# A change to a kernel

A Trainium2 kernel in Tile. Each change is traced through the code before it is run; then its result is given, and at the end why.

## The inputs

From the reference program:

~~~python
D_MODEL = 1024
BATCH = 1
SEQ = 256
DEPTH = 2
CTX_LEN = 256
GRID_W = 64
CONV_DIM = 512
CONV_WIDTH = 31
LRU_DIM = 512
LRU_BLOCKS = 8
LRU_CONV = 4
LRU_C = 8.0
GDN_HEADS = 4
GDN_HEAD_DIM = 128
GDN_DIM = GDN_HEADS * GDN_HEAD_DIM
GDN_CONV = 4
GDN_CHUNK = 64
ATT_HEADS = 8
ATT_KV_HEADS = 2
ATT_HEAD_DIM = 64
ATT_DIM = ATT_HEADS * ATT_HEAD_DIM
ATT_KV_DIM = ATT_KV_HEADS * ATT_HEAD_DIM
ATT_WINDOW = 128
ATT_BLOCK = 128
ROPE_BASE = 10000.0
N_BRANCH = 4
D_FF = 2816
LN_EPS = 1e-5
NORM_EPS = 1e-6
DEEPNORM_ALPHA = (2 * DEPTH) ** 0.25
DEEPNORM_BETA = (8 * DEPTH) ** -0.25
IN_WIDTHS = (CONV_DIM, CONV_DIM, LRU_DIM, LRU_DIM, 3 * GDN_DIM, GDN_DIM, 2 * GDN_HEADS, 2 * GDN_HEADS, ATT_DIM, ATT_KV_DIM, ATT_KV_DIM, N_BRANCH * D_MODEL)
IN_TOTAL = sum(IN_WIDTHS)
kernel_name = 'hybrid_conv_lru_deltanet_swa_flow_block'
_first_inputs = setup_inputs
_narrow_inputs = setup_inputs
~~~

The reference program's inputs, by name, type and shape:

~~~text
x: float32 [1, 256, 1024]
c: float32 [1, 1024]
ctx: float32 [1, 256, 1024]
c_ctx: float32 [1024]
ada_w: float32 [2, 1024, 9216]
ada_b: float32 [2, 9216]
norm_g: float32 [2, 3, 1024]
norm_b: float32 [2, 3, 1024]
ffn_w_in: float32 [2, 2, 1024, 5632]
ffn_w_out: float32 [2, 2, 2816, 1024]
w_in: float32 [2, 1024, 8976]
conv_w: float32 [2, 31, 512]
conv_b: float32 [2, 512]
conv_norm_g: float32 [2, 512]
conv_norm_b: float32 [2, 512]
lru_conv_w: float32 [2, 2, 4, 512]
lru_conv_b: float32 [2, 2, 512]
lru_w_r: float32 [2, 2, 8, 64, 64]
lru_b_r: float32 [2, 2, 512]
lru_w_i: float32 [2, 2, 8, 64, 64]
lru_b_i: float32 [2, 2, 512]
lru_lam: float32 [2, 2, 512]
gdn_conv_w: float32 [2, 2, 4, 1536]
gdn_a_log: float32 [2, 2, 4]
gdn_dt_bias: float32 [2, 2, 4]
gdn_norm_g: float32 [2, 128]
att_sink: float32 [2, 8]
proj_conv: float32 [2, 512, 1024]
proj_lru: float32 [2, 512, 1024]
proj_gdn: float32 [2, 512, 1024]
proj_att: float32 [2, 512, 1024]
w_out: float32 [2, 1024, 1024]
~~~

## The kernel

This version passes the check below. Parts that the changes do not touch are left out, as marked.

~~~python
import math
from contextlib import ExitStack
import numpy as np
import concourse.bacc as bacc
import concourse.bass as bass
import concourse.tile as tile
from concourse import mybir
from concourse._compat import with_exitstack
from concourse.bass_utils import run_bass_kernel_spmd
F32 = mybir.dt.float32
F32R = mybir.dt.float32r
BF16 = mybir.dt.bfloat16
AF = mybir.ActivationFunctionType
ALU = mybir.AluOpType
P = 128
D = 1024
KD = D // P
# ... lines 18 to 21 left out
NORM_EPS = 1e-6
ALPHA = (2 * DEPTH) ** 0.25
F_SPLIT = ((0, 8), (8, 16), (16, 22))
DBG = None
Z_CA, Z_CG, Z_LX, Z_LG, Z_GQ, Z_GK, Z_GV, Z_GZ, Z_AQ, Z_AK, Z_AV, Z_GATE = (
    0, 4, 8, 12, 16, 20, 24, 28, 32, 36, 37, 38)
V_CW, V_CB, V_CG, V_CBB, V_LW, V_LB, V_BR, V_BI, V_LAM, V_GW, V_AL, V_DT, V_GN, V_SK, V_N = (
# ... lines 29 to 34 stand in the diff
        self.tc, self.nc, self.t, self.out = tc, tc.nc, t, out
        self.sb = ctx.enter_context(tc.tile_pool(name="sb", bufs=1))
        self.pp = ctx.enter_context(tc.tile_pool(name="pp", bufs=1, space=bass.MemoryType.PSUM))
        self.dr = ctx.enter_context(tc.tile_pool(name="dr", bufs=1, space=bass.MemoryType.DRAM))
        self.n_ck, self.lo = 0, "DDP"
# ... lines 40 to 46 stand in the diff
        return self.sb.tile([P, 512], dt, tag=tag, bufs=self.UNITS[tag], name=tag)
    def T(self, dt=F32):
        return self.unit("T", dt)
    def G(self, dt=F32):
        return self.unit("G", dt)
    def slot(self, tag, dt=F32, name=None):
        return self.sb.tile([P, 2048], dt, tag=tag, bufs=self.SLOTS[tag], name=name or tag)
    def F(self, dt=F32, name="F"):
        return self.slot("F", dt, name)
    def Y(self, dt=F32, name="Y"):
        return self.slot("Y", dt, name)
    def ps(self, tag="pm"):
        return self.pp.tile([P, 512], F32, tag=tag, bufs=self.BANKS[tag], name=tag)
    def small(self, n, name, bufs=4):
        return self.sb.tile([P, n], F32, tag="sm_" + name, bufs=bufs, name=name)
    def pair(self, src, tag, at=(None, None)):
        raw = self.slot(tag, name="raw")
        self.nc.sync.dma_start(raw.rearrange("p (a c) -> p a c", a=2), src.rearrange("a p c -> p a c"))
        return [self.chunk(None, at[a], raw[:, a * 1024:(a + 1) * 1024]) for a in range(2)]
    def chunk(self, src, at=None, raw=None):
        nc = self.nc
        pool_lo = self.lo[self.n_ck % len(self.lo)] == "P"
        self.n_ck += 1
# ... lines 70 to 84 stand in the diff
        eng = self.nc.gpsimd if pool_lo else self.nc.vector
        eng.tensor_sub(lo, src, hi.bitcast(F32))
    def consts(self):
        nc, sb = self.nc, self.sb
        self.ident = sb.tile([P, P], F32, name="ident")
        nc.scalar.dma_start(self.ident, self.t["ident"])
        self.identr = sb.tile([P, P], F32R, name="identr")
        nc.vector.tensor_copy(self.identr, self.ident)
        self.mhalf = sb.tile([P, 4], F32, name="mhalf")
        nc.vector.memset(self.mhalf, -0.5)
        self.modT = [sb.tile([P, 72, 2], F32, name=f"modT{l}") for l in range(DEPTH)]
        self.adab = sb.tile([P, DEPTH, 72], F32, name="adab")
        nc.scalar.dma_start(self.adab, self.t["adab"])
        self.xspill = self.dr.tile([2, P, 2048], F32, name="xspill")
    def load_c(self):
        nc = self.nc
        cb = self.sb.tile([P, 2, D], F32, tag="B", bufs=2, name="cb")
        for s in range(2):
            nc.scalar.dma_start(cb[:, s], self.t["cc"][s:s + 1].to_broadcast([P, D]))
# ... lines 104 to 106 left out
    def ada(self, l, j, kind):
        i0 = (3 * j + kind) * KD
        def step(k):
            self.ada_dot(l, i0 + k)
            if k == KD - 2:
                self.ada_end(l, i0, kind, KD)
        return [lambda k=k: step(k) for k in range(0, KD, 2)]
    def ada_dot(self, l, i):
        nc = self.nc
        w = self.Y(name="wa")
        w3 = w.rearrange("p (a c) -> p a c", a=2)
        nc.sync.dma_start(w3, self.t["adaw"][l, i:i + 2].rearrange("a p c -> p a c"))
        for a in range(2):
            for s in range(2):
                junk = self.sb.tile([P, D], BF16, tag="M", bufs=2, name="junk")
                nc.vector.scalar_tensor_tensor(junk, w3[:, a], 1.0, self.cb[:, s], op0=ALU.mult, op1=ALU.mult,
                                               accum_out=self.modT[l][:, i + a, s:s + 1])
    def ada_end(self, l, i0, kind, n):
# ... lines 125 to 128 left out
        if kind == 1:
            nc.vector.tensor_scalar(m, m, 1.0, None, op0=ALU.add)
    def gate_rows(self, l, j, w, streams):
        nc = self.nc
        g = self.sb.tile([P, 2, D], F32, tag="B", bufs=2, name="gate")
        i0 = (3 * j + 2) * KD
        for s in streams:
            for h in range(2):
                ps = self.ps("px")
                for k in range(4):
                    nc.tensor.matmul(ps[:, k * P:(k + 1) * P],
                                     self.modT[l][:, i0 + 4 * h + k, s:s + 1].to_broadcast([P, P]),
                                     self.ident, start=True, stop=True)
                nc.scalar.activation(g[:, s, h * 512:(h + 1) * 512], ps, AF.Copy, scale=w)
        self.gate = g
    def norm_rows(self, l, j):
        nc = self.nc
        self.ng = []
        for n in ("norm_g", "norm_b"):
            r = self.sb.tile([P, D], F32, tag="R", bufs=2, name=n)
            nc.scalar.dma_start(r, self.t[n][l, j:j + 1].to_broadcast([P, D]))
            self.ng.append(r)
    def rstd(self, var, eps, n=1, name="r"):
        nc = self.nc
        v = self.small(n, name + "v", 2)
        nc.vector.tensor_scalar(v, var, eps, None, op0=ALU.add)
# ... lines 155 to 157 left out
    def stats(self, halves, name):
        nc = self.nc
        st = self.small(12, name + "s", 2)
        for i, h in enumerate(halves):
            nc.vector.bn_stats(st[:, 6 * i:6 * i + 6], h)
        mv = self.small(2, name + "mv", 2)
        nc.vector.bn_aggr(mv, st[:, :6 * len(halves)])
        r = self.rstd(mv[:, 1:2], LN_EPS, name=name)
        nm = self.small(1, name + "nm", 2)
        nc.vector.tensor_scalar(nm, mv[:, 0:1], r, -1.0, op0=ALU.mult, op1=ALU.mult)
        return r, nm
    def norm(self, src, r, nm):
        o = []
        for h in src:
            n = self.T()
            self.nc.scalar.activation(n, h, AF.Identity, bias=nm, scale=r)
            o.append(n)
        return o
# ... lines 176 to 188 stand in the diff
        nc.vector.tensor_scalar(v, var[:, 0:1], var[:, 1:2], LN_EPS, op0=ALU.add, op1=ALU.add)
        nc.gpsimd.tensor_tensor(r, v, self.mhalf[:, :1], op=ALU.pow)
        return nm, r, junk
    def normed(self, t, sums):
        nc = self.nc
        x = self.xh(t)
        nm, r, n = self.centre(sums, x)
        b = self.small(1, "nb")
        nc.vector.tensor_scalar(b, nm, r, None, op0=ALU.mult)
        for h in range(2):
            nc.scalar.activation(n[h], x[h], AF.Identity, bias=b, scale=r)
        return n
    def modulate(self, l, j, t, sums, dst):
# ... lines 202 to 204 left out
        xn = self.normed(t, sums)
        tok = slice(t * P, (t + 1) * P)
        mt = self.modT[l]
        for h in range(2):
            ps = self.ps("pg")
            for k in range(4):
                nc.tensor.transpose(ps[:, k * P:(k + 1) * P], xn[h][:, k * P:(k + 1) * P], self.ident)
            hf = self.T()
            for k in range(4):
                i = 4 * h + k
                sh = mt[:, 3 * j * KD + i, s:s + 1]
                sc = mt[:, (3 * j + 1) * KD + i, s:s + 1]
                o, p = hf[:, k * P:(k + 1) * P], ps[:, k * P:(k + 1) * P]
                if k % 2:
                    nc.scalar.activation(o, p, AF.Identity, bias=sh, scale=sc)
                else:
                    nc.vector.tensor_scalar(o, p, sc, sh, op0=ALU.mult, op1=ALU.add)
            h3 = hf.rearrange("p (k c) -> p k c", k=4)
            self.split(hh[:, 4 * h:4 * h + 4, tok], hl[:, 4 * h:4 * h + 4, tok], h3)
    def new_h(self):
        return tuple(self.sb.tile([P, KD, 512], F32R, tag="H", bufs=2, name="h") for _ in range(2))
# ... lines 226 to 232 stand in the diff
            u2 = self.unit("M")
            nc.vector.scalar_tensor_tensor(u2, x[h], nm, self.ng[0][:, c], op0=ALU.add, op1=ALU.mult)
            nc.vector.scalar_tensor_tensor(x[h], u2, r, self.ng[1][:, c], op0=ALU.mult, op1=ALU.add,
                                           accum_out=out[:, h:h + 1])
        return out
    def mm3(self, ps, w, x, first, last):
        (wh, wl), (xh, xl) = w, x
        nc = self.nc
        nc.tensor.matmul(ps, wh, xh, start=first, stop=False)
# ... lines 242 to 248 stand in the diff
        oc = slice(o + c.start, o + c.stop)
        sg = self.G()
        nc.scalar.activation(sg[:, c], pg[:, c], AF.Silu)
        hf = self.G()
        nc.vector.tensor_mul(hf[:, c], sg[:, c], pu[:, c])
        self.split(hid[i // 4][0][:, oc], hid[i // 4][1][:, oc], hf[:, c])
    def down_mm(self, ps, hid, t, n, i, w):
        for k2 in range(2):
            o = (2 * i + k2) % 4 * 512 + t * P
            hk = tuple(x[:, o:o + P] for x in hid[(2 * i + k2) // 4])
            self.mm3(ps, hk, self.sub(w, k2, 512), i + k2 == 0, i == n - 1 and k2 == 1)
    def up_mm(self, ps, w, H, g, k):
        self.mm3(ps[:, g], self.sub(w, k), (H[0][:, k, g], H[1][:, k, g]), k == 0, k == KD - 1)
    def ffn(self, l, f, j, tiles, H, fill, after, start=False):
        lat = len(tiles) == 2
        c = slice(256, 512) if lat else slice(0, 512)
        groups = [c] if lat or start else [slice(0, 256), slice(256, 512)]
        fill = list(fill)
        n_f = 0
        self.lo = "D" if lat else "DDP"
        chunk = self.chunk
        def two(src, at=(None, None)):
            if lat:
                return self.pair(src, "Y", at)
            return [chunk(src[a], at[a]) for a in range(2)]
        for fi, (m0, m1) in enumerate(F_SPLIT):
            hid = []
            m = m0
            if fi == 0:
                nh = 2 if start else 3
                at = ((None, None), (None, "F" if lat else "Y"), ("B" if lat else "Y", "F"))
                ws = [two(self.t["f1"][l, f, 2 * (m0 + i):2 * (m0 + i) + 2], at[i]) for i in range(nh)]
                hid.append((self.F(F32R), self.F(F32R)))
                for g in groups:
                    if start:
                        pss = [[self.ps() for _ in range(2)], [self.ps(), self.ps("px")]]
                        for k in range(KD):
                            for i in range(nh):
                                for e in range(2):
                                    self.up_mm(pss[i][e], ws[i][e], H, g, k)
                        for i in range(nh):
                            self.hidden(hid, i, *pss[i], g)
                    else:
                        for i in range(nh):
                            pg = [self.ps() for _ in range(2)]
                            for e in range(2):
                                for k in range(KD):
                                    self.up_mm(pg[e], ws[i][e], H, g, k)
                            self.hidden(hid, i, *pg, g)
                m += nh
            for m in range(m, m1):
                w = two(self.t["f1"][l, f, 2 * m:2 * m + 2])
                pg = [self.ps() for _ in range(2)]
                for e in range(2):
                    for k in range(KD):
                        self.up_mm(pg[e], w[e], H, c, k)
                if (m - m0) % 4 == 0:
                    hid.append((self.F(F32R), self.F(F32R)))
                self.hidden(hid, m - m0, *pg, c)
# ... lines 308 to 313 left out
            src = [[self.t["f2"][l, f, dh, i] for i in range(m0 // 2, m1 // 2)] for dh in range(2)]
            if fi < len(F_SPLIT) - 1:
                for dh in range(2):
                    ps = {t: self.ps("px" if t == 3 else "pm") for t in tiles}
                    ws = []
                    for i in range(n):
                        if not i % 2:
                            i0 = m0 // 2 + i
                            ws += two(self.t["f2"][l, f, dh, i0:i0 + 2])
                        w = ws[i]
                        for t in tiles:
# ... lines 325 to 327 left out
                    for t in tiles:
                        self.resid(t, dh, ps[t], ALPHA if fi == 0 else 1.0)
            else:
                while fill:
                    fill.pop(0)()
                at = (("Y", "Y", "F"), (None, None, None))
                ws = [[chunk(src[dh][i], at=at[dh][i]) for i in range(n)] for dh in range(2)]
                for t in tiles:
                    sums = self.small(2, "sum")
                    for dh in range(2):
                        ps = self.ps()
                        for i in range(n):
                            self.down_mm(ps, hid, t, n, i, ws[dh][i])
                        self.resid(t, dh, ps, 1.0, sums)
                    after(t, sums)
    def resid(self, t, dh, ps, scale, sums=None):
        nc = self.nc
        x = self.xh(t)[dh]
        t1 = self.unit("M")
        nc.vector.tensor_mul(t1, ps, self.gate[:, 0 if t < 2 else 1, dh * 512:(dh + 1) * 512])
# ... lines 348 to 355 left out
    def z_mm(self, ps, w, H, c):
        for k in range(KD):
            self.mm3(ps[:, c], self.sub(w, k), (H[0][:, k, c], H[1][:, k, c]), k == 0, k == KD - 1)
    def z(self, l, i, H, c):
        if i in self.zw:
            return self.zw.pop(i)
        w = self.chunk(self.t["win"][l, i])
        ps = self.ps()
        self.z_mm(ps, w, H, c)
        return ps
    def z_head(self, l, H, idx):
        self.zw = {}
        ws = [self.chunk(self.t["win"][l, i], at="F" if n >= 3 else None) for n, i in enumerate(idx)]
# ... lines 369 to 373 left out
    def conv4(self, acc, src, w, bias=None):
# ... lines 375 to 386 left out
        V = nc.vector
# ... lines 388 to 390 left out
        nc.scalar.activation(e, a, AF.Exp, scale=-1.0)
        V.tensor_scalar(r, e, 2.0, None, op0=ALU.add)
# ... lines 393 to 398 left out
        V.scalar_tensor_tensor(q, q, 1.0, e, op0=ALU.add, op1=ALU.mult)
        V.tensor_scalar(a, z, 0.0, None, op0=ALU.max)
        V.scalar_tensor_tensor(q, q, 2.0, a, op0=ALU.mult, op1=ALU.add)
        return q
    def gdn_conv(self, l, H, last, ty, cv, after):
        nc = self.nc
        c = slice(256, 512) if last and ty == 0 else slice(0, 512)
        s0 = 1 if c.start else 0
        for h in range(4):
            ps = self.z(l, (Z_GQ, Z_GK, Z_GV)[ty] + h, H, c)
            v = ps.rearrange("p (s t) -> p s t", s=2)[:, s0:]
            for d in range(2):
                src = v if d == 0 else v[:, :, ::-1]
                acc = self.G()
                a3 = acc.rearrange("p (s t) -> p s t", s=2)[:, s0:]
# ... lines 414 to 422 left out
    def gdn_scalars(self, l, H):
        nc = self.nc
        V = nc.vector
        raw, hi, lo = self.G()[:, :P], self.G(F32R)[:, :P], self.G(F32R)[:, :P]
        nc.scalar.dma_start(raw, self.t["wab"][l])
        self.split(hi, lo, raw)
        ps = self.ps("pg")
# ... lines 430 to 433 left out
        pt = self.ps("pg")
# ... lines 435 to 442 left out
            pd = self.ps("pg")
# ... lines 444 to 466 left out
        V.tensor_scalar(be, be, 0.5, 0.5, op0=ALU.mult, op1=ALU.add)
        pg = self.ps("pg")
# ... lines 469 to 495 left out
        pr = self.ps("pg")
# ... lines 497 to 507 left out
        ps = self.ps("pg")
# ... lines 509 to 514 left out
    def gdn_keys(self, q, k, dec, q0):
        nc = self.nc
        V = nc.vector
# ... lines 518 to 546 left out
        v3 = lambda a: a.rearrange("p (d n) -> p d n", d=2)
# ... lines 548 to 554 left out
            pk = self.ps("pg")
# ... lines 556 to 592 left out
            pq = self.ps("pg")
# ... lines 594 to 599 left out
    def gdn_scan(self, last):
        nc = self.nc
        V = nc.vector
# ... lines 603 to 622 left out
            pw, pu = self.ps("pg"), self.ps("pg")
# ... lines 624 to 641 left out
        for n in range(N_CH):
# ... lines 643 to 647 left out
            if n:
                pa = self.ps("pg")
                for d in dirs:
                    for h in range(4):
                        hs = slice(32 * h, 32 * h + 32)
                        nc.tensor.matmul(pa[hs, d * P:(d + 1) * P], w[:, d, 3, i * P + 32 * h:i * P + 32 * h + 32],
                                         S(d, n)[:, h * P:(h + 1) * P], start=True, stop=True)
                for d in dirs:
                    vn[d] = self.small(P, "vn", 4)
                    V.scalar_tensor_tensor(vn[d], pa[:, d * P:(d + 1) * P], col(gs["nbp"], d, n), w[:, d, 1, c],
                                           op0=ALU.mult, op1=ALU.add)
            if n < N_CH - 1:
                pu = [None, None]
                for d in dirs:
                    kx = self.G()
# ... lines 663 to 669 left out
                    pu[d] = self.ps("pg")
# ... lines 671 to 678 left out
            if n >= q0:
                po = self.ps("pg")
                for d in dirs:
# ... lines 682 to 684 left out
                    if n == 0:
                        nc.scalar.activation(o[:, oc], pe, AF.Copy, scale=col(gs["rq"], d, n))
                    else:
# ... lines 688 to 690 left out
                        nc.scalar.activation(o[:, oc], pq, AF.Copy, scale=col(gs["eq"], d, n))
                        V.scalar_tensor_tensor(o[:, oc], pe, col(gs["rq"], d, n), o[:, oc], op0=ALU.mult, op1=ALU.add)
# ... lines 693 to 696 left out
    def gdn(self, l, H, last, extra, att):
        nc = self.nc
        V = nc.vector
        dr = lambda n, s: self.dr.tile(s, F32, tag=n, bufs=1, name=n)
        q0 = 8 if last else 0
        self.gc_t = self.sb.tile([P, 776], F32, tag="R", bufs=2, name="gcst")
        nc.sync.dma_start(self.gc_t, self.t["gcst"])
        self.capr = self.sb.tile([P, P], F32R, tag="capr", bufs=1, name="capr")
        nc.scalar.copy(self.capr, self.gcst("cap"))
        self.gsp = dr("gsp", [8, P, 2, 3, 256])
        self.asp, self.ospill = (dr(n, [8, P, 2, 256]) for n in ("asp", "ospill"))
        self.ascr = dr("ascr", [2, P, 2048])
        self.rscr = dr("rscr", [P, 1024])
        self.szspill = dr("szspill", [P, 4, 512])
        def one(h):
            if extra:
                extra.pop(0)()
        k, q = ([self.F(name="cv") for _ in range(2)] for _ in range(2))
        self.gdn_conv(l, H, last, 1, k, one)
        self.gdn_scalars(l, H)
        dec = [self.Y(name="dec") for _ in range(2)]
# ... lines 718 to 724 stand in the diff
            nc.sync.dma_start(self.gsp[j:, :, d, 2].rearrange("q p c -> p q c"),
                              q[d].rearrange("p (q c) -> p q c", q=8)[:, j:])
        keys = self.gdn_keys(q, k, dec, q0)
# ... lines 728 to 739 stand in the diff
            for d in range(2):
                pv = self.transposed(v[d], g)
                vs = self.G()
                if d:
                    V.tensor_copy(vs, pv)
# ... lines 745 to 754 stand in the diff
        tok = slice(go * P, (go + 1) * P)
        for x, d, g in ((o1, 1, (1 - go) if go < 2 else (5 - go)), (ot, 0, go)):
            nc.sync.dma_start(x.rearrange("p (q c) -> p q c", q=2),
                              self.ospill[2 * g:2 * g + 2, :, d].rearrange("q p c -> p q c"))
        nc.sync.dma_start(sz.rearrange("p (h t) -> p h t", h=4), self.szspill[:, :, tok])
        pj = self.ps("pg")
        for i in range(4):
            nc.tensor.matmul(pj[:, (3 - i) * P:(4 - i) * P], self.gcst("J"), o1[:, i * P:(i + 1) * P],
                             start=True, stop=True)
        V.tensor_add(ot, pj, ot)
        sq = self.small(4, "osq", 1)
        for i in range(4):
            nc.scalar.activation(pj[:, i * P:(i + 1) * P], ot[:, i * P:(i + 1) * P], AF.Square,
                                 accum_out=sq[:, i:i + 1])
        V.tensor_scalar(sq, sq, 1.0 / 128, 4 * NORM_EPS, op0=ALU.mult, op1=ALU.add)
        rr = self.small(4, "orr", 1)
        nc.gpsimd.tensor_tensor(rr, sq, self.mhalf[:, :4], op=ALU.pow)
        o3 = ot.rearrange("p (n e) -> p n e", n=4)
        V.tensor_mul(o3, o3, rr.unsqueeze(2).to_broadcast([P, 4, P]))
        pt = self.ps("pg")
        for i in range(4):
            nc.tensor.transpose(pt[:, i * P:(i + 1) * P], ot[:, i * P:(i + 1) * P], self.ident)
        p4 = pt.rearrange("p (n h t) -> p n h t", n=4, h=4)
        for h in range(4):
            y3 = o1[:, h * P:(h + 1) * P].rearrange("p (n t) -> p n t", n=4)
# ... lines 780 to 786 stand in the diff
        ps = self.z(l, Z_GZ + h, H, c)
        th = self.G()
        nc.scalar.activation(th[:, c], ps[:, c], AF.Tanh, scale=0.5)
        f = self.G()
        nc.vector.scalar_tensor_tensor(f[:, c], th[:, c], 1.0, ps[:, c], op0=ALU.add, op1=ALU.mult)
        nc.gpsimd.tensor_scalar(f[:, c], f[:, c], 0.5, 0.0, op0=ALU.mult, op1=ALU.add)
        nc.sync.dma_start(self.szspill[:, h, c], f[:, c])
    def lru_init(self):
        nc = self.nc
        V = nc.vector
        vec = self.vec
        nl = self.small(8, "nl", 1)
        V.tensor_scalar(nl, vec[:, V_LAM:V_LAM + 8], -1.0, None, op0=ALU.mult)
# ... lines 800 to 805 left out
        V.tensor_scalar(hb, vec[:, V_BR:V_BR + 16], 0.5, None, op0=ALU.mult)
        self.lc = dict(c2=c2, c4=c4, hb=hb, wk=[self.Y(name="lru") for _ in range(2)])
    def lru(self, l, H, last, i):
        nc = self.nc
        V = nc.vector
        vec = self.vec
        oc = slice(256, 512) if last else slice(0, 512)
        c2, c4, hb = self.lc["c2"], self.lc["c4"], self.lc["hb"]
        ps = self.z(l, Z_LX + i, H, slice(0, 512))
        xs = self.T()
        nc.scalar.copy(xs, ps)
        v = xs.rearrange("p (s t) -> p s t", s=2)
        pg = self.z(l, Z_LG + i, H, oc)
        w = self.T()
        nc.scalar.activation(w[:, oc], pg[:, oc], AF.Square)
        V.scalar_tensor_tensor(w[:, oc], w[:, oc], 0.044715, pg[:, oc], op0=ALU.mult, op1=ALU.mult)
        V.tensor_add(w[:, oc], w[:, oc], pg[:, oc])
        nc.scalar.activation(w[:, oc], w[:, oc], AF.Tanh, scale=math.sqrt(2 / math.pi))
        V.scalar_tensor_tensor(w[:, oc], w[:, oc], 1.0, pg[:, oc], op0=ALU.add, op1=ALU.mult)
        wl = self.T()
        nc.scalar.dma_start(wl, self.t["lruw"][l, i])
        A, B = self.lc["wk"]
        xc, tr, ti, u = A[:, :1024], A[:, 1024:], B[:, :1024], B[:, 1024:]
        for d in range(2):
            src = v if d == 0 else v[:, :, ::-1]
            j = d * 4 + i
            dc = slice(d * 512, (d + 1) * 512)
            cw = vec[:, V_LW + j * 4:V_LW + j * 4 + 4]
            x3 = xc[:, dc].rearrange("p (s t) -> p s t", s=2)
            nc.gpsimd.tensor_scalar(x3, src, cw[:, 3:4], vec[:, V_LB + j:V_LB + j + 1], op0=ALU.mult, op1=ALU.add)
            for q in range(3):
                V.scalar_tensor_tensor(x3[:, :, 3 - q:], src[:, :, :256 - 3 + q], cw[:, q:q + 1], x3[:, :, 3 - q:],
                                       op0=ALU.mult, op1=ALU.add)
            pr, pi = self.ps("px"), self.ps("px")
            nc.tensor.matmul(pr, wl[:, (2 * d) * P:(2 * d + 1) * P], xc[:, dc], start=True, stop=True)
            nc.tensor.matmul(pi, wl[:, (2 * d + 1) * P:(2 * d + 2) * P], xc[:, dc], start=True, stop=True)
            nc.scalar.activation(tr[:, dc], pr, AF.Tanh, scale=0.5, bias=hb[:, j:j + 1])
            nc.scalar.activation(ti[:, dc], pi, AF.Tanh, scale=0.5, bias=hb[:, 8 + j:9 + j])
            nc.scalar.activation(u[:, dc], tr[:, dc], AF.Tanh, scale=c2[:, j:j + 1], bias=c2[:, j:j + 1])
            nc.scalar.activation(tr[:, dc], tr[:, dc], AF.Exp, scale=c4[:, j:j + 1], bias=c4[:, j:j + 1])
        nc.scalar.activation(u, u, AF.Sqrt, scale=-1.0)
        V.scalar_tensor_tensor(xc, ti, 1.0, xc, op0=ALU.add, op1=ALU.mult)
        V.scalar_tensor_tensor(u, tr, 1.0, u, op0=ALU.add, op1=ALU.mult)
        nc.gpsimd.tensor_mul(u, u, xc)
        for d in range(2):
            dc = slice(d * 512, (d + 1) * 512)
            V.tensor_tensor_scan(ti[:, dc], tr[:, dc], u[:, dc], 0.0, ALU.mult, ALU.add)
        hs = xc[:, :512]
        r3 = lambda a: a.rearrange("p (s t) -> p s t", s=2)[:, (1 if last else 0):]
        nc.gpsimd.tensor_add(r3(hs), r3(ti[:, :512]), r3(ti[:, 512:])[:, :, ::-1])
        V.scalar_tensor_tensor(w[:, oc], w[:, oc], 0.25, hs[:, oc], op0=ALU.mult, op1=ALU.mult)
        nc.sync.dma_start(self.ysp[1][:, i, oc], w[:, oc])
    def conv_init(self):
        V = self.nc.vector
        vec = self.vec
        cw = vec[:, V_CW:V_CW + 124]
# ... lines 862 to 906 stand in the diff
                nc.tensor.transpose(pt[:, i * P:(i + 1) * P], n[:, i * P:(i + 1) * P], self.ident)
            v = self.T()
            v3 = v.rearrange("p (i t) -> p i t", i=4)
            V.tensor_mul(v3, pt.rearrange("p (i t) -> p i t", i=4), g4)
# ... lines 911 to 917 stand in the diff
        full = slice(0, 512)
        c = slice(256, 512) if last else full
        S = {"pr": []}
        def load():
            ac = self.sb.tile([P, 898], F32, tag="R", bufs=2, name="acst")
            nc.sync.dma_start(ac, self.t["acst"])
            S["ac"] = ac
        def rope(ps, c, f):
            rot, cos, sin = S["ac"][:, 0:128], S["ac"][:, 128:384], S["ac"][:, 384:640]
            nc.scalar.copy(f[:, c], ps[:, c])
            pr = self.ps("px")
            nc.tensor.matmul(pr[:, :256], rot, f[:, 256:], start=True, stop=True)
            a = self.T()
# ... lines 931 to 933 left out
        def k():
            load()
            S["kv"] = self.slot("B", name="kv")
# ... lines 937 to 941 left out
            for i in range(2):
                kk = u[i]
                V.tensor_scalar(kk, kf, S["ac"][:, 896 + i:897 + i], None, op0=ALU.mult)
                S["kz"].append(kk)
        def v():
            pv = self.z(l, Z_AV, H, full)
            vf = self.T()
            nc.scalar.copy(vf, pv)
            pt = self.ps("px")
            for t in range(4):
                nc.tensor.transpose(pt[:, t * P:(t + 1) * P], vf[:, t * P:(t + 1) * P], self.ident)
            nc.scalar.copy(S["vt"], pt)
        def q(g):
            if g == 0:
                S["q"] = self.slot("B", name="q")
# ... lines 957 to 964 left out
    def att_scores(self, S, t, g):
        nc = self.nc
        V = nc.vector
        sk = self.vec[:, V_SK:V_SK + 8].rearrange("p (k g) -> p g k", k=2)[:, g]
# ... lines 969 to 972 left out
        ps = [self.ps("px") for _ in range(w // 256)]
        if t < 2:
            ps = [ps[0][:, :w], ps[0][:, w:]]
        for kv in range(2):
            nc.tensor.matmul(ps[kv], q, S["kz"][kv][:, :w], start=True, stop=t < 2)
            if t >= 2:
                o = 5 - t
                nc.tensor.matmul(ps[kv][:, o * P:(o + 1) * P], self.ident, band[t - 2], start=False, stop=True)
            V.reduce_max(mx[:, kv:kv + 1], ps[kv], axis=mybir.AxisListType.X)
        V.scalar_tensor_tensor(mx, mx, 0.125, sk, op0=ALU.mult, op1=ALU.max)
        V.tensor_sub(es, sk, mx)
        V.tensor_scalar(mx, mx, -1.0, None, op0=ALU.mult)
        pr = [self.T() for _ in range(w // 256)]
        if t < 2:
            pr = [pr[0][:, :w], pr[0][:, w:]]
        for kv in range(2):
            nc.scalar.activation(pr[kv], ps[kv], AF.Exp, scale=0.125, bias=mx[:, kv:kv + 1],
# ... lines 990 to 993 left out
        S["pr"].append((pr, den))
    def att_values(self, S, t, g):
        nc = self.nc
        V = nc.vector
# ... lines 998 to 1000 left out
        if g == 0:
            S["ya"] = self.T()
        pt = [self.ps("px") for _ in range(w // 256)]
        if t < 2:
            pt = [pt[0][:, :w], pt[0][:, w:]]
        for kv in range(2):
            for kt in range(nk):
                nc.tensor.transpose(pt[kv][:, kt * P:(kt + 1) * P], pr[kv][:, kt * P:(kt + 1) * P], self.ident)
            nc.scalar.copy(pr[kv], pt[kv])
# ... lines 1010 to 1017 left out
                     po[:, :P].rearrange("p (k e) -> p k e", k=2), den.unsqueeze(2).to_broadcast([P, 2, 64]))
        if g == 3:
            pt = self.ps("px")
            for e in range(4):
                nc.tensor.transpose(pt[:, e * P:(e + 1) * P], S["ya"][:, e * P:(e + 1) * P], self.ident)
            yt = self.T()
# ... lines 1024 to 1030 stand in the diff
            o = slice(i * 512 + c.start, i * 512 + c.stop)
            self.split(y[0][:, o], y[1][:, o], v[:, c])
        for e in range(2):
            self.dbg(f"y{self.l}_{('conv', 'lru', 'gdn', 'att')[b]}_{e}",
                     y[e].bitcast(F32).rearrange("p (g t) -> p g t", g=4)[:, :, c])
        return y
    def merge(self, l, b, y, H, last, first, i2):
        nc = self.nc
        c = slice(256, 512) if last else slice(0, 512)
# ... lines 1040 to 1050 stand in the diff
                th = self.unit("M")
                nc.scalar.activation(th[:, c], pg[:, c], AF.Tanh, scale=0.5)
                ps = self.ps("pg" if b in (0, 2) else "pm")
                for k in range(4):
                    o = k * 512
                    self.mm3(ps[:, c], self.sub(w, 4 * m + k),
                             tuple(a[:, o + c.start:o + c.stop] for a in y), k == 0, k == 3)
                dst = self.mrg[i // 4][:, (i % 4) * 512 + c.start:(i % 4) * 512 + c.stop]
                if first:
                    nc.vector.scalar_tensor_tensor(dst, th[:, c], 1.0, ps[:, c], op0=ALU.add, op1=ALU.mult)
                else:
                    nc.vector.scalar_tensor_tensor(th[:, c], th[:, c], 1.0, ps[:, c], op0=ALU.add, op1=ALU.mult)
                    nc.gpsimd.tensor_add(dst, dst, th[:, c])
    def mixer(self, l, H, last, after):
        nc = self.nc
        tiles = (2, 3) if last else (0, 1, 2, 3)
        c = slice(256, 512) if last else slice(0, 512)
        self.vec = self.sb.tile([P, V_N], F32, tag="vec", bufs=1, name="vec")
        nc.scalar.dma_start(self.vec, self.t["vec"][l])
        self.l = l
        self.ysp = [self.dr.tile([P, 4, 512], F32, tag=f"ysp{b}", bufs=1, name="ysp") for b in range(4)]
        for s in range(2):
            if not (last and s == 0):
                nc.sync.dma_start(self.xspill[s], self.x[s])
# ... lines 1075 to 1080 stand in the diff
        self.lo = "DP"
        self.lru(l, H, last, 0)
        y = self.y_split(3, c)
        for i in range(4):
            self.merge(l, 3, y, H, last, True, i)
# ... lines 1086 to 1107 stand in the diff
                self.x[s] = self.Y(name="x")
# ... lines 1109 to 1124 stand in the diff
            self.mm3(ps, tuple(a[:, k, t * P:(t + 1) * P] for a in mh), self.sub(w, k2, 512), k == 0, k == KD - 1)
    def run(self):
        nc = self.nc
        self.consts()
        self.x = [self.Y(name="x") for _ in range(2)]
        for s in range(2):
            nc.sync.dma_start(self.x[s], self.t["xall"][s])
        self.load_c()
        H = self.new_h()
        for k in range(0, KD, 2):
            for kind in (1, 0):
                self.ada_dot(0, kind * KD + k)
                self.ada_end(0, kind * KD + k, kind, 2)
        for t in range(4):
            sums = self.small(2, "sum")
            for h, x in enumerate(self.xh(t)):
                junk = self.T()
                nc.scalar.activation(junk, x, AF.Identity, accum_out=sums[:, h:h + 1])
            self.modulate(0, 0, t, sums, H)
        def boundary(l, j):
            box = {}
            def after(t, sums):
                sums = self.post_norm(t, sums)
                if "H" not in box:
                    box["H"] = self.new_h()
                self.modulate(l, j, t, sums, box["H"])
            return box, after
        every = (0, 1, 2, 3)
        for l in range(DEPTH):
# ... lines 1154 to 1163 left out
            if not last:
# ... lines 1165 to 1168 left out
                for s in range(2):
                    self.dbg(f"xc{l}_{s}", self.x[s])
                H = box["H"]
            else:
                def fin(t, sums):
                    self.post_norm(t, sums)
# ... lines 1175 to 1182 left out
def tables():
# ... lines 1184 to 1188 left out
    parts = [same & (i % 32 == 31 - j % 32), same, same & (i <= j), cap, i % 32 == j % 32, i % 32 == 31 - j % 32,
             hm, hm]
    o["gcst"] = np.concatenate([x.astype(np.float32) for x in parts], 1)
# ... lines 1192 to 1207 left out
def lay(a):
    c = np.ascontiguousarray
    L = DEPTH
# ... lines 1211 to 1238 left out
    pt = lambda v, n: v.reshape(L, n, P).transpose(0, 2, 1)
    hd = lambda v: np.repeat(v.transpose(0, 2, 1), 32, 1)
    bc = lambda v: np.repeat(v[:, None], P, 1)
    vec = [
# ... lines 1243 to 1264 left out
~~~

## The check

Each version is built for the chip and then run in the instruction-level simulator with its race detector on. The run must end, and the outputs must be finite and agree with the reference within bounds. A version can fail by a data race, a semaphore race, a deadlock, NaN or inf, wrong values, a read of memory that it has not written, or a refusal by the build. The simulator fills memory that was never written with NaN and refuses most reads of bytes that still belong to an earlier tile. Tile gives a tile its slot at its first write; tiles of one tag take their slots in the order in which the code first writes them, while other ready work may be reordered; a deadlock over slots is found when the kernel is built. The race detector takes semaphore waits and drains, with what follows from them, as order. Queue order serves between TensorE's matmuls and transposes, except in the row-tile case below; on another engine it does not order a compute instruction's write after an earlier compute instruction's read, whatever the distance. It also counts as data races, when nothing orders them, two engines on one PSUM bank and 32-partition quadrant, reads included; two matmuls from different row tiles of one tiling mode into one bank and quadrant; and two Pool instructions in which different Q7 cores both read or both write the same 16 partitions, the cores being counted from each operand's start partition. A wait on an engine's compute instruction covers its earlier compute instructions. Most reads of SBUF or PSUM bytes last written under another tensor's name are refused, padding included.

## Change 1, to the kernel above

~~~diff
--- before.py
+++ after.py
@@ -29,6 +29,8 @@
     0, 124, 128, 132, 136, 168, 176, 184, 192, 200, 296, 298, 300, 301, 309)
 NEG = -1e30
 N_CH = 16
+LOW = 20000
+CONV_AT = ((1, 5, 7, 9), (0, 1, 5, 8))
 KEYS = (2, 2, 2, 2, 8, 2, 2, 1)
 class Net:
     def __init__(self, ctx, tc, t, out):
@@ -40,7 +42,7 @@
     def dbg(self, name, ap):
         if DBG is not None:
             DBG(self.nc, name, ap)
-    UNITS = {"T": 8, "G": 8, "M": 2}
+    UNITS = {"T": 6, "G": 8, "M": 2, "C": 2}
     SLOTS = {"F": 5, "Y": 4, "B": 2}
     BANKS = {"pm": 3, "pg": 3, "px": 2}
     def unit(self, tag, dt=F32):
@@ -70,15 +72,23 @@
         if raw is None:
             raw = self.sb.tile([P, 1024], F32, tag="wr", bufs=2, name="wr")
             nc.sync.dma_start(raw, src)
-        if at:
-            w = self.slot(at, F32R, name="w" + at)
-            hi, lo = w[:, :1024], w[:, 1024:]
+        elif isinstance(raw, str):
+            raw = self.slot(raw, name="raw")[:, :1024]
+            nc.sync.dma_start(raw, src)
+        if at == "G":
+            hi, lo = ([self.G(F32R) for _ in range(2)] for _ in range(2))
+            parts = [(hi[k], lo[k], raw[:, k * 512:(k + 1) * 512]) for k in range(2)]
         else:
-            hi = self.sb.tile([P, 1024], F32R, tag="wh", bufs=3, name="wh")
-            lo = self.sb.tile([P, 1024], F32R, tag="wl", bufs=3, name="wl")
-        nc.scalar.copy(hi, raw)
-        eng = nc.gpsimd if pool_lo else nc.vector
-        eng.tensor_sub(lo, raw, hi.bitcast(F32))
+            if at:
+                w = self.slot(at, F32R, name="w" + at)
+                hi, lo = w[:, :1024], w[:, 1024:]
+            else:
+                hi = self.sb.tile([P, 1024], F32R, tag="wh", bufs=3, name="wh")
+                lo = self.sb.tile([P, 1024], F32R, tag="wl", bufs=3, name="wl")
+            parts = [(hi, lo, raw)]
+        for h, l, r in parts:
+            nc.scalar.copy(h, r)
+            (nc.gpsimd if pool_lo else nc.vector).tensor_sub(l, r, h.bitcast(F32))
         return hi, lo
     def split(self, hi, lo, src, pool_lo=True):
         self.nc.scalar.copy(hi, src)
@@ -176,13 +186,14 @@
     def xh(self, t):
         b = self.x[t // 2]
         return [b[:, (t % 2) * D + h * 512:(t % 2) * D + (h + 1) * 512] for h in range(2)]
-    def centre(self, sums, halves):
+    def centre(self, sums, halves, unit=None):
         nc = self.nc
         nm, ns = self.small(1, "nm"), self.small(1, "ns")
         nc.vector.tensor_scalar(ns, sums[:, 0:1], sums[:, 1:2], -1.0 / (32 * D), op0=ALU.add, op1=ALU.mult)
         nc.vector.tensor_scalar(nm, sums[:, 0:1], sums[:, 1:2], -1.0 / D, op0=ALU.add, op1=ALU.mult)
         var = self.small(2, "var")
-        junk = [self.T(), self.T()]
+        unit = unit or self.T
+        junk = [unit(), unit()]
         for h, x in enumerate(halves):
             nc.scalar.activation(junk[h], x, AF.Square, bias=ns, scale=1.0 / 32, accum_out=var[:, h:h + 1])
         v, r = self.small(1, "v"), self.small(1, "r")
@@ -226,7 +237,7 @@
     def post_norm(self, t, sums):
         nc = self.nc
         x = self.xh(t)
-        nm, r, u = self.centre(sums, x)
+        nm, r, u = self.centre(sums, x, self.G)
         out = self.small(2, "sum")
         for h in range(2):
             c = slice(h * 512, (h + 1) * 512)
@@ -242,7 +253,7 @@
         nc.tensor.matmul(ps, wh, xl, start=False, stop=False)
         nc.tensor.matmul(ps, wl, xh, start=False, stop=last)
     def sub(self, w, k, n=P):
-        return tuple(x[:, k * n:(k + 1) * n] for x in w)
+        return tuple(x[k] if isinstance(x, list) else x[:, k * n:(k + 1) * n] for x in w)
     def hidden(self, hid, i, pg, pu, c):
         nc = self.nc
         o = (i % 4) * 512
@@ -718,7 +729,11 @@
         for g in range(4):
             for d in range(2):
                 self.gdn_decay(d, g, dec[d][:, g * 512:(g + 1) * 512])
+        place = CONV_AT[l]
+        conv = lambda k: [self.conv(l, H, last, i) for i in range(4) if place[i] == k]
+        conv(0)
         self.gdn_conv(l, H, last, 0, q, one)
+        conv(1)
         v = [self.F(name="cv"), self.Y(name="cv")]
         for d in range(2):
             j = 4 if last else 0
@@ -728,12 +743,14 @@
         def more(h):
             for _ in range(KEYS[h]):
                 next(keys, None)
+            conv(2 + h)
         self.gdn_conv(l, H, last, 2, v, more)
         for h in range(4):
             for _ in range(KEYS[4 + h]):
                 next(keys, None)
             self.gdn_z(l, H, last, h)
             att(h)
+            conv(6 + h)
         for _ in keys:
             pass
         for g in range(4):
@@ -745,10 +762,14 @@
                 else:
                     nc.scalar.copy(vs, pv)
                 self.to_scan(1, g, d, vs)
+        conv(10)
         self.gdn_scan(last)
-        for go in ((2, 3) if last else range(4)):
-            self.gdn_out(go)
-    def gdn_out(self, go):
+    def y_part(self, y, tok, v):
+        h, l = (a.rearrange("p (i t) -> p i t", i=4)[:, :, tok] for a in y)
+        self.split(h, l, v, pool_lo=False)
+    def new_y(self):
+        return self.Y(F32R, "y"), self.Y(F32R, "y")
+    def gdn_out(self, go, y):
         nc = self.nc
         V = nc.vector
         o1, ot, sz = self.G(), self.G(), self.G()
@@ -780,7 +801,7 @@
             V.scalar_tensor_tensor(y3, p4[:, :, h], self.vec[:, V_GN:V_GN + 1],
                                    sz[:, h * P:(h + 1) * P].rearrange("p (n t) -> p n t", n=4),
                                    op0=ALU.mult, op1=ALU.mult)
-        nc.sync.dma_start(self.ysp[2][:, :, tok], o1.rearrange("p (h t) -> p h t", h=4))
+        self.y_part(y, tok, o1.rearrange("p (h t) -> p h t", h=4))
     def gdn_z(self, l, H, last, h):
         nc = self.nc
         c = slice(256, 512) if last else slice(0, 512)
@@ -862,45 +883,50 @@
         V.tensor_scalar(cw, cw, 0.5, None, op0=ALU.mult)
         cg = vec[:, V_CG:V_CG + 8]
         V.tensor_scalar(cg, cg, 0.5, None, op0=ALU.mult)
-        self.cc = dict(cw=cw, cg=cg, accs=[])
+        self.cc = dict(cw=cw, cg=cg)
+        self.cspill = self.dr.tile([P, 4, 512], F32, tag="cspill", bufs=1, name="cspill")
     def conv(self, l, H, last, i):
         nc = self.nc
         V = nc.vector
         vec = self.vec
         s0 = 1 if last else 0
         c = slice(256 * s0, 512)
+        n = c.stop - c.start
         cw = self.cc["cw"]
-        if True:
-            pg = self.z(l, Z_CG + i, H, c)
-            u = self.T()
-            nc.scalar.activation(u[:, c], pg[:, c], AF.Tanh, scale=0.5)
-            pa = self.z(l, Z_CA + i, H, c)
-            V.scalar_tensor_tensor(u[:, c], u[:, c], 1.0, pa[:, c], op0=ALU.add, op1=ALU.mult)
-            acc = self.T()
-            w = lambda j: cw[:, i * 31 + j:i * 31 + j + 1]
-            nc.scalar.activation(acc[:, c], u[:, c], AF.Identity, scale=w(15), bias=vec[:, V_CB + i:V_CB + i + 1])
-            u3, a3 = (x.rearrange("p (s t) -> p s t", s=2)[:, s0:] for x in (u, acc))
-            for j in range(31):
-                d = j - 15
-                if d == 0:
-                    continue
-                o, x = (a3[:, :, :256 - d], u3[:, :, d:]) if d > 0 else (a3[:, :, -d:], u3[:, :, :256 + d])
-                V.scalar_tensor_tensor(o, x, w(j), o, op0=ALU.mult, op1=ALU.add)
-            self.cc["accs"].append(acc)
-    def conv_norm(self, last):
+        u = self.unit("C")
+        u, acc = (u[:, :256], u[:, 256:]) if last else (u, self.unit("C"))
+        pg = self.z(l, Z_CG + i, H, c)
+        nc.scalar.activation(u, pg[:, c], AF.Tanh, scale=0.5)
+        pa = self.z(l, Z_CA + i, H, c)
+        V.scalar_tensor_tensor(u, u, 1.0, pa[:, c], op0=ALU.add, op1=ALU.mult)
+        w = lambda j: cw[:, i * 31 + j:i * 31 + j + 1]
+        nc.scalar.activation(acc, u, AF.Identity, scale=w(15), bias=vec[:, V_CB + i:V_CB + i + 1])
+        u3, a3 = (x.rearrange("p (s t) -> p s t", t=256) for x in (u, acc))
+        p0 = self.tc.cur_priority
+        self.tc.cur_priority = p0 + LOW
+        for j in range(31):
+            d = j - 15
+            if d == 0:
+                continue
+            o, x = (a3[:, :, :256 - d], u3[:, :, d:]) if d > 0 else (a3[:, :, -d:], u3[:, :, :256 + d])
+            V.scalar_tensor_tensor(o, x, w(j), o, op0=ALU.mult, op1=ALU.add)
+        nc.sync.dma_start(self.cspill[:, i, c], acc)
+        self.tc.cur_priority = p0
+    def conv_norm(self, last, y):
         nc = self.nc
         V = nc.vector
         s0 = 1 if last else 0
-        cg, accs = self.cc["cg"], self.cc["accs"]
+        cg = self.cc["cg"]
         g4 = cg[:, :4].unsqueeze(2).to_broadcast([P, 4, P])
         b4 = cg[:, 4:].unsqueeze(2).to_broadcast([P, 4, P])
         for t in range(2 * s0, 4):
             tok = slice(t * P, (t + 1) * P)
+            n = self.T()
+            nc.sync.dma_start(n.rearrange("p (i t) -> p i t", i=4), self.cspill[:, :, tok])
             pt = self.ps("px")
             for i in range(4):
-                nc.tensor.transpose(pt[:, i * P:(i + 1) * P], accs[i][:, tok], self.ident)
+                nc.tensor.transpose(pt[:, i * P:(i + 1) * P], n[:, i * P:(i + 1) * P], self.ident)
             r, nm = self.stats([pt], "b")
-            n = self.T()
             nc.scalar.activation(n, pt, AF.Identity, scale=r, bias=nm)
             pt = self.ps("px")
             for i in range(4):
@@ -911,7 +937,7 @@
             V.tensor_add(v3, v3, b4)
             nc.scalar.activation(n, v, AF.Tanh)
             V.scalar_tensor_tensor(v, n, 1.0, v, op0=ALU.add, op1=ALU.mult)
-            nc.sync.dma_start(self.ysp[0][:, :, tok], v3)
+            self.y_part(y, tok, v3)
     def att_z(self, l, H, last):
         nc = self.nc
         V = nc.vector
@@ -1024,7 +1050,7 @@
             nc.scalar.copy(yt, pt)
             nc.sync.dma_start(self.ysp[3][:, :, t * P:(t + 1) * P], yt.rearrange("p (g t) -> p g t", g=4))
     def y_split(self, b, c):
-        y = (self.Y(F32R, "y"), self.Y(F32R, "y"))
+        y = self.new_y()
         for i in range(4):
             v = self.T()
             self.nc.sync.dma_start(v[:, c], self.ysp[b][:, i, c])
@@ -1040,11 +1066,11 @@
         if True:
             w = self.chunk(self.t["prj"][l, b, i2])
             if last and b in (0, 2):
-                i = Z_GATE + 8 * b + 2 * i2
-                gw = self.pair(self.t["win"][l, i:i + 2], "F")
                 for m in range(2):
-                    self.zw[i + m] = self.ps()
-                    self.z_mm(self.zw[i + m], gw[m], H, c)
+                    i = Z_GATE + 8 * b + 2 * i2 + m
+                    gw = self.chunk(self.t["win"][l, i], raw="F" if m else None)
+                    self.zw[i] = self.ps()
+                    self.z_mm(self.zw[i], gw, H, c)
             for m in range(2):
                 i = 2 * i2 + m
                 pg = self.z(l, Z_GATE + 8 * b + i, H, c)
@@ -1075,6 +1101,7 @@
         self.z_head(l, H, [Z_GK + h for h in range(4)] + [Z_AK if last else Z_GQ])
         S, extra = self.att_z(l, H, last)
         self.lo = "P"
+        self.conv_init()
         self.gdn(l, H, last, extra, lambda t: self.att(S, t) if t in tiles else None)
         self.lru_init()
         self.mrg = [self.sb.tile([P, 2048], F32, tag="B", bufs=2, name="mrg") for _ in range(2)]
@@ -1086,22 +1113,37 @@
             if i < 3:
                 self.lru(l, H, last, i + 1)
         y = self.y_split(1, c)
-        self.conv_init()
         for i in range(4):
-            self.conv(l, H, last, i)
             self.merge(l, 1, y, H, last, False, i)
         self.lo = "D" if last else "DP"
-        y = self.y_split(2, c)
+        yc = self.new_y()
+        self.conv_norm(last, yc)
+        yg = self.new_y()
+        for t in tiles:
+            self.gdn_out(t, yg)
+        if last:
+            mh = [a.rearrange("p (k t) -> p k t", k=KD) for a in (self.F(F32R), self.F(F32R))]
+            spots = ("F", "F", "G", "G", "Y", None, None, None)
+        else:
+            spots = ("F", "F", "F", "F", "F", "G", "G", None)
+        ws = {}
+        def fetch(n0, n1):
+            for n in range(n0, n1):
+                ws[n] = self.chunk(self.t["wo"][l, n // 4, n % 4], at=spots[n])
         for i in range(4):
-            self.merge(l, 2, y, H, last, False, i)
-        self.conv_norm(last)
-        y = self.y_split(0, c)
+            self.merge(l, 0, yc, H, last, False, i)
+            if i < 2:
+                fetch(2 * i, 2 * i + 2)
         for i in range(4):
-            self.merge(l, 0, y, H, last, False, i)
-        mh = self.new_h()
-        for i in range(KD):
-            s = self.mrg[i // 4][:, (i % 4) * 512 + c.start:(i % 4) * 512 + c.stop]
-            self.split(mh[0][:, i, c], mh[1][:, i, c], s, pool_lo=not last)
+            self.merge(l, 2, yg, H, last, False, i)
+            if last:
+                self.mh_split(mh, i, c)
+            elif i < 3:
+                fetch(4 + i, 5 + i)
+        if not last:
+            mh = self.new_h()
+            for i in range(4):
+                self.mh_split(mh, i, c)
         self.x = [None, None]
         for s in range(2):
             if not (last and s == 0):
@@ -1109,16 +1151,20 @@
                 nc.sync.dma_start(self.x[s], self.xspill[s])
         self.gate_rows(l, 1, 0.5, (1,) if last else (0, 1))
         self.norm_rows(l, 1)
-        ws = [[self.chunk(self.t["wo"][l, dh, i], at="F" if 4 * dh + i >= 3 else None) for i in range(4)]
-              for dh in range(2)]
+        fetch(4 if last else 7, 8)
         for t in tiles:
             sums = self.small(2, "sum")
             for dh in range(2):
                 ps = self.ps()
                 for i in range(4):
-                    self.wo_mm(ps, mh, t, i, ws[dh][i])
+                    self.wo_mm(ps, mh, t - 2 if last else t, i, ws[4 * dh + i])
                 self.resid(t, dh, ps, ALPHA, sums)
             after(t, sums)
+    def mh_split(self, mh, i2, c):
+        n = c.stop - c.start
+        for i in (2 * i2, 2 * i2 + 1):
+            s = self.mrg[i // 4][:, (i % 4) * 512 + c.start:(i % 4) * 512 + c.stop]
+            self.split(mh[0][:, i, :n], mh[1][:, i, :n], s, pool_lo=n == 512 and i % 2 == 0)
     def wo_mm(self, ps, mh, t, i, w):
         for k2 in range(2):
             k = 2 * i + k2
~~~

### Trace

1. Hunks in order.
- Constants `LOW`, `CONV_AT`.
- `UNITS`: T 8 to 6, C 2 new; each unit is [P,512].
- `chunk`: a string `raw` takes a slot, and `at == "G"` takes four G units.
- `centre` gains `unit`; `post_norm` passes `self.G`.
- `sub` indexes lists.
- `gdn` calls `conv(k)` at eleven places, and `gdn_scan` is no longer followed by `gdn_out`.
- `y_part` and `new_y` are new; `gdn_out` writes y directly.
- `conv` works on C units and spills to DRAM `cspill`; `conv_norm` reads it back.
- `merge` fetches gate weights by `chunk`, one with raw in F.
- `mixer`: `conv_init` moves early, `spots` and `fetch` are new, and mh sits in F when last.
- `wo_mm` takes t-2 when last.

2. Space. Units were 8+8+2 = 18 and are now 6+8+2+2 = 18, at 2 KiB each. `cspill` is DRAM. SBUF does not grow.

3. `conv`, i=0, l=1 (last): `u[:, :256], u[:, 256:]` splits one C unit, and n=256. `u3` becomes [P,1,256] through t=256. `pg[:, c]` has 256 columns, so shapes match. For l=0, u and acc are two C units of 512 and s=2. The next conv needs both slots, so it waits for the spill of the previous acc. Nothing in the tap loop takes a later C unit, so low priority only delays. CONV_AT[0] = (1,5,7,9): `conv(1)` covers 1, `conv(2+h)` covers 2..5 and `conv(6+h)` covers 6..9, so all four run. CONV_AT[1] = (0,1,5,8): all four run as well.

4. Does `conv` hold PSUM across slow taps? `pg` and `pa` are last read by the Tanh and the first stt, both before the priority is raised. They are released early.

5. `conv_norm`: n is loaded from `cspill[:, :, tok]`, every column of which in c was spilled under that name. Transposes read n, and then the Identity activation overwrites n after them, a dependency Tile tracks. Four T or fewer are live at a time, against 6.

6. Y slots: `y_split(1)` holds 2 and lru's wk 2, both finished before the merges of b=0. yc takes 2 and yg takes 2, so four in all. x is taken after merge(2), when yc and yg drain. When last, x[1] plus spot 4 fit.

7. F slots when last: ws[0] and ws[1] take 2, raw F takes 1 in passing, mh takes 2 at first write. The total is 5. When not last, ws[0..4] take exactly 5, while mh uses H and `merge` takes no F. Both fit, provided the earlier cv tiles are done, and their readers precede.

8. `mh_split` when last writes `mh[..][:, i, :n]` with n=256 and KD=8, which is 2048 per F tile. Readers use t-2 = 0,1, columns 0..255. The indices agree.

9. G slots. With `at == "G"`, `hi, lo = ([self.G(F32R) for _ in range(2)] for _ in range(2))` makes four units per chunk. Not last: spots 5 and 6 are "G", so 8 units, the whole tag. They are first written in `fetch(5,6)` and `fetch(6,7)`, and read as ws[4*dh+i] at dh=1, i=1 and 2, for every t in 0..3. Their last reader is t=3, dh=1. Who else takes G before that? `after(t, sums)` calls `post_norm`, and there `self.centre(sums, x, self.G)` has `junk = [unit(), unit()]`, written by the Square activation. So the junk of t=0 cannot be placed until the wo matmuls of t=3, dh=1 have run. Can those run ahead?

10. Run l=0. pm has 3 banks. A = t0/dh0, B = t0/dh1, C = t1/dh0. `resid(0,0)` and `resid(0,1)` read A and B through M units and free them. t1/dh1 goes to A and t2/dh0 to B. t2/dh1 needs C, which `resid(1,0)` frees. That call writes `t1 = self.unit("M")` with `tensor_mul(t1, ps, ...)`.

11. M has 2 slots, first written in code order. Before `resid(1,0)` come the two `u2 = self.unit("M")` of post_norm(0). u2 needs only x, nm and ng, so both can be written, h=0 and h=1, filling the tag. Each is released by `scalar_tensor_tensor(x[h], u2, r, ...)`. r comes from `var`, which is the accum_out of the Square activations into the G junk. If the u2 are instead unwritten, order still puts them ahead, and the second h needs a slot before `resid(1,0)` can have one.

12. The cycle: junk(t0) waits for ws[5] and ws[6]. They wait for t2/dh1 and t3/dh1. Those wait for bank C. Bank C waits for `resid(1,0)`, which waits for an M slot. The M slot waits for r, and r waits for junk(t0). No member can be reordered out: the M order is fixed and pm has three banks. Reordering matmuls helps only as far as t2/dh0.

13. The last layer for comparison: ws[2] and ws[3] in G are dh=0 weights for tiles 2 and 3. The last reader is t3/dh0, the third pm tile, needing no later resid. G frees there, so that layer would get through. Layer 0 has four tiles and dh=1 weights in G, so it does not.

14. Remaining places. In `merge`, raw F and wh/wl rotate normally. The split in `y_part` is on ScalarE and VectorE from SBUF, which is legal. `list` handling in `sub` for n=512 gives k2 = 0,1, matching the two halves. No wrong index is seen.

15. Forecast: the finding is a slot cycle over G, M and pm in layer 0's output projection, certain on every schedule and met when the kernel is built, before any value could be compared. The other traced places close. The lines left out of `resid` would have to change the M write, and the printed one already shows it.

Verdict before the run: it deadlocks (chance of passing: 5 in 100).

### Result

The version deadlocked.

~~~text
DeadlockException: Deadlock detected!
Tile norm_g_10646 (needed by I-10647, InstDMACopy from kernel.py::159) is waiting for a slot of tag 'R' of pool 'sb' (bufs=2); all of that tag's slots are held by norm_b_9369, norm_g_9367.
Tile wh_9870 (needed by I-9872, InstTensorCopy from kernel.py::90) is waiting for a slot of tag 'wh' (without tag= or offset=, a tile's tag is its name) of pool 'sb' (bufs=3); all of that tag's slots are held by wh_9373, wh_9858, wh_9864.
Tile G_9439 (needed by I-9441, InstActivation from kernel.py::198) is waiting for a slot of tag 'G' (without tag= or offset=, a tile's tag is its name) of pool 'sb' (bufs=8); all of that tag's slots are held by G_9098, G_9099, G_9100, G_9101, G_9210, G_9211, G_9212, G_9213.
Tile M_9523 (needed by I-9524, InstTensorTensor from kernel.py::358) is waiting for a slot of tag 'M' (without tag= or offset=, a tile's tag is its name) of pool 'sb' (bufs=2); all of that tag's slots are held by M_9448, M_9451.
Tile wa_10295 (needed by I-10296, InstDMACopy from kernel.py::128) is waiting for a slot of tag 'Y' of pool 'sb' (bufs=4); all of that tag's slots are held by wY_9876, wY_9881, x_9338, x_9340.
Tile wr_10227 (needed by I-10228, InstDMACopy from kernel.py::74) is waiting for a slot of tag 'wr' (without tag= or offset=, a tile's tag is its name) of pool 'sb' (bufs=2); all of that tag's slots are held by wr_9868, wr_9884.
Tile wF_9886 (needed by I-9887, InstTensorCopy from kernel.py::90) is waiting for a slot of tag 'F' of pool 'sb' (bufs=5); all of that tag's slots are held by wF_8563, wF_8568, wF_8675, wF_8680, wF_8991.
Tile pm_9644 (needed by I-9645, InstMatmult from kernel.py::252) is waiting for a slot of tag 'pm' (without tag= or offset=, a tile's tag is its name) of pool 'pp' (bufs=3); all of that tag's slots are held by pm_9498, pm_9526, pm_9616.
[cut]
~~~

## Trying a fix

Steps 9 to 12 found it: G_9439 is the Square junk of post_norm(0), barred by eight G weight units; M_9523, behind M_9448 and M_9451, is resid(1,0); pm_9644 is t2/dh1. The junk needs a tag that holds no projection weight; C is idle here.

~~~diff
--- before.py
+++ after.py
@@ -238,5 +238,5 @@
         nc = self.nc
         x = self.xh(t)
-        nm, r, u = self.centre(sums, x, self.G)
+        nm, r, u = self.centre(sums, x, lambda: self.unit("C"))
         out = self.small(2, "sum")
         for h in range(2):
~~~

C has two units of 512 columns, which is exactly the junk of one tile; the Square activations release them and no weight sits there, so M and pm drain. The layer's convolutions have spilled by then, and T keeps its six slots free of this junk. No space is added. What remains is a fault that the deadlock hid, such as a slot shortage in the last layer or a race in the new conv or mh code. Chance of passing: 83 in 100.

The patched version passed the check.

The pass confirms that moving the `post_norm` junk off G opens the ring; the try cures the fault, though the patched version was not run on a chip. It gives up the eight G units behind that junk for two C units, which the next layer's first `conv` shares. The cause's "needs a tag that holds no projection weight" is too strong: keeping one of the two "G" entries of `spots` out of G would leave four units, untested.

## Why change 1 failed

A slot is free for a new tile only when the readers of its holder are done, and here those readers stood behind the waiter; the rule comes from the message and the code. Before the change the junk came from T, where no projection weight was placed, and the `wo` weights used F, `wh` and `wl`, so G never entered the projection.

On a chip. The build stops while the instructions are being ordered, so no program exists and nothing reaches a chip.

The trace in hindsight. The forecast was right, and steps 9 to 12 decided it. Step 7's count of five F weights in layer 0 matches the five `wF` holders. Step 4 goes too far in saying that `pg` and `pa` are released early: the Tanh that reads `pg` writes `u`, a C unit. From the second `conv` of layer 0 on, that write waits for a C slot that the previous `conv` keeps until its low-priority taps are done, so banks already filled for `pg` and `pa` can stay held across those taps. This plays no part in the ring. Step 15 noted that part of `resid` is left out, but the printed `tensor_mul` settles that doubt.

The deadlock does not test the closures of steps 3 to 8 for the last layer, nor any values. The patched version passed with those parts unchanged, which supports them; for step 4 it shows only that the longer hold of the banks causes no failure. Step 13, the last layer getting through with its junk in G, was run in neither version: the build of the first stopped, and the patched version takes that junk from C. No second fault showed.

To carry over. When long-lived weights are parked in a scratch tag, count whether they leave it fewer slots than its other users need, and check whether anything inside the loop that reads them, callbacks such as `after` included, takes that tag before the last read. Then follow the small tags (here M and the pm banks) to see whether that last read can run ahead.
